# A change to a kernel

A Trainium2 kernel in Tile. Each change is traced through the code before it is run; then its result is given, and at the end why.

## The inputs

From the reference program:

~~~python
D_MODEL = 1024
BATCH = 1
SEQ = 512
DEPTH = 1
HEAD_DIM = 64
NSA_HEADS = 8
NSA_KV_GROUPS = 2
NSA_HPG = NSA_HEADS // NSA_KV_GROUPS
NSA_WIDTH = NSA_HEADS * HEAD_DIM
NSA_KV_WIDTH = NSA_KV_GROUPS * HEAD_DIM
CMP_LEN = 32
CMP_STRIDE = 16
CMP_HIDDEN = 2 * HEAD_DIM
SLC_BLOCK = 64
SLC_TOPN = 16
WINDOW = 512
MOBA_HEADS = 8
MOBA_WIDTH = MOBA_HEADS * HEAD_DIM
MOBA_BLOCK = 256
MOBA_TOPK = 3
TOTAL_HEADS = NSA_HEADS + MOBA_HEADS
Q_CHUNK = 32
RMS_EPS = 1e-6
COL_WIDTHS = (NSA_WIDTH, 6 * NSA_KV_WIDTH, 3 * NSA_HEADS, NSA_WIDTH, 3 * MOBA_WIDTH, MOBA_WIDTH, 2 * D_MODEL)
IN_COLS = NSA_WIDTH + 6 * NSA_KV_WIDTH + 3 * NSA_HEADS + NSA_WIDTH + 3 * MOBA_WIDTH + MOBA_WIDTH + 2 * D_MODEL
kernel_name = 'hybrid_nsa_moba_gated_block'
_drawn_inputs = setup_inputs
def setup_inputs(seed: int = 0) -> dict:
    key = jax.random.key(seed)
    ks = jax.random.split(key, 13)
    def nrm(k, shape, s):
        return jax.random.normal(k, shape, jnp.float32) * s
    return {
        'x': nrm(ks[0], (BATCH, SEQ, D_MODEL), 1.0),
        'norm_pre': 1.0 + nrm(ks[1], (DEPTH, D_MODEL), 0.1),
        'w_in': nrm(ks[2], (DEPTH, D_MODEL, IN_COLS), D_MODEL ** -0.5),
        'cmp_pe_k': nrm(ks[3], (DEPTH, CMP_LEN, HEAD_DIM), 0.1),
        'cmp_w1_k': nrm(ks[4], (DEPTH, CMP_LEN, HEAD_DIM, CMP_HIDDEN), (CMP_LEN * HEAD_DIM) ** -0.5),
        'cmp_w2_k': nrm(ks[5], (DEPTH, CMP_HIDDEN, HEAD_DIM), CMP_HIDDEN ** -0.5),
        'cmp_pe_v': nrm(ks[6], (DEPTH, CMP_LEN, HEAD_DIM), 0.1),
        'cmp_w1_v': nrm(ks[7], (DEPTH, CMP_LEN, HEAD_DIM, CMP_HIDDEN), (CMP_LEN * HEAD_DIM) ** -0.5),
        'cmp_w2_v': nrm(ks[8], (DEPTH, CMP_HIDDEN, HEAD_DIM), CMP_HIDDEN ** -0.5),
        'w_branch_a': nrm(ks[9], (DEPTH, NSA_WIDTH, D_MODEL), NSA_WIDTH ** -0.5),
        'w_branch_b': nrm(ks[10], (DEPTH, MOBA_WIDTH, D_MODEL), MOBA_WIDTH ** -0.5),
        'w_o': nrm(ks[11], (DEPTH, D_MODEL, D_MODEL), D_MODEL ** -0.5),
        'norm_post': 1.0 + nrm(ks[12], (DEPTH, D_MODEL), 0.1),
    }
def setup_inputs(seed=0):
    import zlib
    import numpy as np
    out = dict(_drawn_inputs(seed))
    spreads = {}
    factors = {'cmp_pe_k': 8.0}
    for name, (base, spread) in spreads.items():
        noise = np.random.default_rng([zlib.crc32(name.encode()), seed]).standard_normal(out[name].shape)
        drawn = base * np.exp(spread * noise) if base else spread * noise
        out[name] = __import__('jax').numpy.asarray(drawn.astype(out[name].dtype))
    for name, factor in factors.items():
        out[name] = (out[name] * factor).astype(out[name].dtype)
    return out
~~~

## The kernel

This version passes the check below. Parts that the changes do not touch are left out, as marked.

~~~python
from contextlib import ExitStack
import numpy as np
import concourse.bass as bass
import concourse.tile as tile
from concourse import mybir
from concourse.masks import make_identity
from concourse._compat import with_exitstack
F32 = mybir.dt.float32
F32R = mybir.dt.float32r
AF = mybir.ActivationFunctionType
ALU = mybir.AluOpType
PSUM = bass.MemoryType.PSUM
T = 512
D = 1024
HD = 64
KT = D // 128
NT = T // 128
G, P = 2, 4
NB = 31
BIG = 1.0e30
EPS = 1e-6
C_QA, C_KC, C_KS, C_VS, C_KW, C_VW = 0, 512, 768, 896, 1024, 1152
C_ZA, C_QB, C_KB, C_VB, C_ZB, C_MG = 1304, 1816, 2328, 2840, 3352, 3864
SLOPES = [float(s) for s in (2.0 ** (-8.0 * np.arange(1, 17) / 16)).astype(np.float32)]
SL_A, SL_B = SLOPES[0::2], SLOPES[1::2]
PO = [0, 128, 384, 768]
TO = {0: 0, 2: 512, 3: 768, 1: 1024}
TQ0 = {0: 0, 1: 1, 2: 2, 3: 2}
@with_exitstack
def hybrid_block(ctx, tc, x, norm_pre, w_in, pe_k, w1_k, w2_k, pe_v, w1_v, w2_v,
# ... lines 31 to 33 left out
    norm_pre, norm_post = norm_pre[0], norm_post[0]
# ... lines 35 to 37 left out
    w2 = {"k": w2_k[0], "v": w2_v[0]}
    act, dve, pool, pe_eng = nc.scalar, nc.vector, nc.gpsimd, nc.tensor
    def enter(**kw):
        return ctx.enter_context(tc.tile_pool(**kw))
    const = enter(name="const", bufs=1)
    wraw = enter(name="wraw", bufs=2)
    wspl = enter(name="wspl", bufs=3)
    psum = enter(name="psum", bufs=2, space=PSUM)
    s4 = enter(name="s4", bufs=14)
    zp = enter(name="zp", bufs=4)
    small = enter(name="small", bufs=2)
    def ps(tag, name):
        return psum.tile([128, 512], F32, tag=tag, name=name)
    def s4tile(name):
        return s4.tile([128, 1024], F32R, tag="s4", name=name)
    mm = pe_eng.matmul
    def f(ap):
        return ap.bitcast(F32)
    def bc_row(v):
        return bass.AP(tensor=v.tensor, offset=v.offset, ap=[[0, 128], [1, D]])
    uh = const.tile([128, KT, T], F32R, name="uh")
    ul = const.tile([128, KT, T], F32R, name="ul")
    ident = const.tile([128, 128], F32, name="ident")
    make_identity(nc, ident)
    neghalf = const.tile([128, 1], F32, name="neghalf")
    pool.memset(neghalf, -0.5)
    def cols(c0, n):
        return w_in[:, c0:c0 + n].rearrange("(k p) c -> p k c", p=128)
    class Chunk:
        def __init__(self, name, load, pieces, gen):
            self.name, self.load, self.pieces, self.gen = name, load, pieces, gen
            self.raw, self.slots = None, {}
        def do_load(self):
            if self.raw is None:
                self.raw = wraw.tile([128, 2048], F32, tag="raw", name="raw_" + self.name)
                self.load(self.raw)
        def split_pieces(self, s):
            def get():
                if s not in self.slots:
                    self.slots[s] = wspl.tile([128, 4096 // 2], F32R, tag="ws", name=f"ws_{self.name}_{s}")
                return self.slots[s]
            res = []
            for fn in self.pieces(s):
                def go(fn=fn):
                    src, hi, lo = fn(self.raw, get())
                    act.activation(hi, src, AF.Copy)
                    dve.tensor_tensor(lo, src, f(hi), op=ALU.subtract)
                res.append(go)
            return res
    def std_pieces(s):
        def piece(k0):
            def fn(raw, slot):
                r = raw.rearrange("p (k c) -> p k c", k=8)[:, k0:k0 + 2, s * 128:(s + 1) * 128]
                v = slot.rearrange("p (h k c) -> p h k c", h=2, k=8)
                return r, v[:, 0, k0:k0 + 2], v[:, 1, k0:k0 + 2]
            return fn
        return [piece(k) for k in range(0, 8, 2)]
    def half_pieces(n):
        kk = 1024 // n
        def pieces(s):
            def piece(k):
                def fn(raw, slot):
                    r = raw.rearrange("p (k c) -> p k c", c=n)[:, s * kk + k]
                    v = slot.rearrange("p (h k c) -> p h k c", h=2, c=n)
                    return r, v[:, 0, k], v[:, 1, k]
                return fn
            return [piece(k) for k in range(kk)]
        return pieces
    def pair_pieces(s):
        def piece(k0):
            def fn(raw, slot):
                r = raw.rearrange("p (k g c) -> p k g c", k=8, g=2)[:, k0:k0 + 2, :, s * 64:(s + 1) * 64]
                v = slot.rearrange("p (h k g c) -> p h k g c", h=2, k=8, g=2)
                return r, v[:, 0, k0:k0 + 2], v[:, 1, k0:k0 + 2]
            return fn
        return [piece(k) for k in range(0, 8, 2)]
    def w1_pieces(s):
        def piece(k0):
            def fn(raw, slot):
                r = raw.rearrange("p (l e) -> p l e", l=16)[:, 8 * s + k0:8 * s + k0 + 2]
                v = slot.rearrange("p (l h e) -> p l h e", l=8, h=2)
                return r, v[:, k0:k0 + 2, 0], v[:, k0:k0 + 2, 1]
            return fn
        return [piece(k) for k in range(0, 8, 2)]
    def proj(slot, dst, kts=range(KT), rh=None, rl=None):
        rh, rl = rh or (lambda k: uh[:, k]), rl or (lambda k: ul[:, k])
        v = slot.rearrange("p (h k c) -> p h k c", h=2, k=8)
        kts = list(kts)
        for n, k in enumerate(kts):
            mm(dst, v[:, 0, k], rh(n), start=(n == 0), stop=False)
            mm(dst, v[:, 0, k], rl(n), start=False, stop=False)
            mm(dst, v[:, 1, k], rh(n), start=False, stop=(n == len(kts) - 1))
            yield 0.65
    def std_gen(name, evac):
        def gen(ch):
            for s in range(2):
                pt = ps("mm", f"mm_{name}_{s}")
                yield from proj(ch.slots[s], pt)
                evac(s, pt)
                yield "slot"
        return gen
    def load_std(c0):
        def load(raw):
            nc.sync.dma_start(raw.rearrange("p (k c) -> p k c", k=8), cols(c0, 256))
        return load
    def load_two(c0, c1):
        def load(raw):
            r = raw.rearrange("p (k g c) -> p k g c", k=8, g=2)
            nc.sync.dma_start(r[:, :, 0], cols(c0, 128))
            nc.sync.dma_start(r[:, :, 1], cols(c1, 128))
        return load
    qs, kst, klo, vst, zs, zpair = {}, {}, {}, {}, {}, {}
    def evac_q(name):
        def evac(pt):
            t = s4tile("q_" + name)
            qs[name] = t
            v = t.rearrange("p (s q) -> p s q", s=2)
            act.activation(v[0:64, 0], pt[0:64], AF.Copy, scale=-0.125)
            act.activation(v[64:128, 1], pt[64:128], AF.Copy, scale=-0.125)
            dve.scalar_tensor_tensor(v[64:128, 0], pt[0:64], -0.125, f(v[0:64, 0]),
                                     op0=ALU.mult, op1=ALU.subtract)
            dve.scalar_tensor_tensor(v[0:64, 1], pt[64:128], -0.125, f(v[64:128, 1]),
                                     op0=ALU.mult, op1=ALU.subtract)
        return evac
    def evac_k(name):
        def evac(pt):
            t = s4tile("k_" + name)
            l = small.tile([128, T], F32R, tag="klo", bufs=4, name="klo_" + name)
            kst[name], klo[name] = t, l
            v = t.rearrange("p (s q) -> p s q", s=2)
            act.activation(v[0:64, 0], pt[0:64], AF.Copy)
            act.activation(v[64:128, 1], pt[64:128], AF.Copy)
            dve.tensor_tensor(l[0:64], pt[0:64], f(v[0:64, 0]), op=ALU.subtract)
            dve.tensor_tensor(l[64:128], pt[64:128], f(v[64:128, 1]), op=ALU.subtract)
            dve.tensor_copy(v[64:128, 0], v[0:64, 0])
            dve.tensor_copy(v[0:64, 1], v[64:128, 1])
        return evac
    def evac_z(idx):
        def evac(pt):
            sg = small.tile([128, T], F32, tag="ev", name=f"sg_{idx}")
            act.activation(sg, pt, AF.Tanh, scale=0.5)
            if idx % 2 == 0:
                zpair[0] = zp.tile([128, 1024], F32, tag="z", name=f"z_{idx}")
            z = zpair[0][:, (idx % 2) * 512:(idx % 2) * 512 + 512]
            zs[idx] = z
            dve.scalar_tensor_tensor(z, sg, 1.0, pt, op0=ALU.add, op1=ALU.mult)
        return evac
    def run(g):
        for _ in g:
            pass
    k2T = {}
    def evac_c(kv):
        def evac(pt):
            t = early.tile([128, 2, 256], F32, name="k2T_" + kv)
            k2T[kv] = t
            v = pt.rearrange("p (t r) -> p t r", r=2)
            act.activation(t[0:64, 0], v[0:64, :, 0], AF.Copy)
            dve.tensor_copy(t[64:128, 0], v[0:64, :, 1])
            act.activation(t[0:64, 1], v[64:128, :, 0], AF.Copy)
            dve.tensor_copy(t[64:128, 1], v[64:128, :, 1])
        return evac
    def w1_gen(kv):
        def gen(ch):
            bh, bl = blk[kv]
            pt = ps("mm", "mm_w1_" + kv)
            for s in range(2):
                v = ch.slots[s].rearrange("p (l e) -> p l e", l=8)
                for l in range(8):
                    lp = 8 * s + l
                    mm(pt[:62, 0:256], bh[:, lp], v[:, l], start=(lp == 0), stop=False)
                    mm(pt[:62, 0:256], bl[:, lp], v[:, l], start=False, stop=(lp == 15))
                    yield 0.22
                yield "slot"
            compress_tail(kv, pt)
        return gen
    def load_w1(kv):
        def load(raw):
            nc.sync.dma_start(raw.rearrange("p (l e) -> p l e", l=16),
                              w1[kv].rearrange("(l r) d e -> (r d) l e", r=2))
        return load
    def vb_gen(c):
        def gen(ch):
            banks = [ps("mm", f"mm_vb{c}_{b}") for b in range(2)]
            for s in range(2):
# ... lines 222 to 249 left out
    def load_pair(c0, c):
        def load(raw):
            r = raw.rearrange("p (k g c) -> p k g c", k=8, g=2)
            for g in range(G):
                nc.sync.dma_start(r[:, :, g], cols(c0 + g * 256 + c * 128, 128))
        return load
    def two_evacs(a, b):
        return lambda s, pt: (a, b)[s](pt)
    mst, mparts, ysp, gtile = {}, {}, {}, {}
    def load_ab(c):
        def load(raw):
            r = raw.rearrange("p (k c) -> p k c", k=8)
            wa = w_a[:, c * 256:c * 256 + 256].rearrange("(g k d) c -> g d k c", g=2, k=4)
            for g in range(2):
                nc.sync.dma_start(r[g * 64:(g + 1) * 64, 0:4], wa[g])
            nc.sync.dma_start(r[:, 4:8], w_b[:, c * 256:c * 256 + 256].rearrange("(k p) c -> p k c", p=128))
        return load
    def gate_evac(which, c):
        def evac(s, pt):
            if s == 0:
                gtile[which] = s4.tile([128, 1024], F32, tag="s4", name=f"g{which}_{c}")
            g = gtile[which][:, s * 512:(s + 1) * 512]
            act.activation(g, pt, AF.Tanh, scale=0.5)
            mparts[which, 2 * c + s] = g
        return evac
    def ab_gen(c):
        def gen(ch):
            for s in range(2):
# ... lines 278 to 288 left out
                if m < 4:
                    t = zp.tile([128, 1024], F32R, tag="z", name=f"m_{m}")
                else:
                    t = (s4 if m < 6 else mp).tile([128, 1024], F32R, tag="s4" if m < 6 else f"m{m}", name=f"m_{m}")
                t = t.rearrange("p (h q) -> p h q", h=2)
                mst[m] = t
                act.activation(t[:, 0], ga, AF.Copy)
                dve.tensor_tensor(t[:, 1], ga, f(t[:, 0]), op=ALU.subtract)
                yield "slot"
        return gen
    def load_wo(n, h):
        def load(raw):
            nc.sync.dma_start(raw.rearrange("p (k c) -> p k c", k=4),
                              w_o[h * 512:(h + 1) * 512, n * 512:(n + 1) * 512]
                              .rearrange("(k p) c -> p k c", p=128))
        return load
    def sel(ch, a, b):
        return Chunk(ch, a, std_pieces, b)
    early_chunks = [
        sel("kcvc", load_std(C_KC), std_gen("kcvc", two_evacs(evac_c("k"), evac_c("v")))),
        sel("ksw", load_two(C_KS, C_KW), std_gen("ksw", two_evacs(evac_k("ks"), evac_k("kw")))),
    ]
    for kv in "kv":
        early_chunks.append(Chunk("w1" + kv, load_w1(kv), w1_pieces, w1_gen(kv)))
    for c in range(2):
        early_chunks.append(Chunk(f"qa{c}", load_pair(C_QA, c), pair_pieces,
                                  std_gen(f"qa{c}", two_evacs(evac_q(f"a{2 * c}"), evac_q(f"a{2 * c + 1}")))))
    za = [Chunk(f"za{c}", load_pair(C_ZA, c), pair_pieces,
# ... lines 317 to 326 left out
    merge_chunks = [ga[0], gb[0], ga[1], gb[1], ab[0], ga[2], gb[2], ab[1], ga[3], gb[3], ab[2], ab[3]]
    wo0_banks = []
    wo1 = {}
    def wo0_gen(h):
        def gen(ch):
            for s in range(2):
                v = ch.slots[s].rearrange("p (h k c) -> p h k c", h=2, k=2)
                for k in range(2):
                    kk = 4 * h + 2 * s + k
                    for tt in range(NT):
                        if kk == 0:
                            wo0_banks.append(ps("st"[tt // 2], f"wo0_{tt}"))
                        a = slice(tt * 128, tt * 128 + 128)
                        o = wo0_banks[tt]
                        mm(o, mst[kk][:, 0, a], v[:, 0, k], start=(kk == 0), stop=False)
                        mm(o, mst[kk][:, 0, a], v[:, 1, k], start=False, stop=False)
                        mm(o, mst[kk][:, 1, a], v[:, 0, k], start=False, stop=(kk == KT - 1))
                        yield 0.65
                yield "slot"
        return gen
    def wo1_gen(h):
        def gen(ch):
            wo1[h] = (ch.slots[0], ch.slots[1])
            yield 0.0
        return gen
    end_chunks = [Chunk(f"wo0{h}", load_wo(0, h), half_pieces(512), wo0_gen(h)) for h in range(2)]
    stream = early_chunks + fill_chunks + merge_chunks + end_chunks
    pos = {c.name: i for i, c in enumerate(stream)}
    state = {"done": -1}
    def stream_gen():
        for i, ch in enumerate(stream):
            for j in (i, i + 1, i + 2):
                if j < len(stream) and (j <= i + 1 or True):
                    if j == i + 2:
                        continue
                    stream[j].do_load()
            if i == 0:
                for s in range(2):
                    for go in ch.split_pieces(s):
                        go()
            nxt = stream[i + 1] if i + 1 < len(stream) else None
            todo = nxt.split_pieces(0) if nxt else []
            s = 0
            for y in ch.gen(ch):
                if y == "slot":
                    for go in todo:
                        go()
                    todo = []
                    if s == 0 and nxt:
                        todo = nxt.split_pieces(1)
                    s += 1
                else:
                    yield y
                    if todo:
                        todo.pop(0)()
            if i + 2 < len(stream):
                stream[i + 2].do_load()
            state["done"] = i
            yield 0.0
    sg = stream_gen()
    def fill(us):
        while us > 0 and (state["done"] < pos["gb1"] or state.get("open")):
            try:
                us -= next(sg)
            except StopIteration:
                return
    def drain_to(name):
        while state["done"] < pos[name]:
            try:
                next(sg)
            except StopIteration:
                return
    early_cm = tc.tile_pool(name="early", bufs=1)
    early = early_cm.__enter__()
    def rstd_of(ss, r, eps):
        dve.tensor_scalar(r, ss, 1.0 / D, eps, op0=ALU.mult, op1=ALU.add)
        pool.tensor_tensor(r, r, neghalf, op=ALU.pow)
    xt = []
    for tt in range(NT):
        t = early.tile([128, D], F32, name=f"x_{tt}")
        (nc.sync if tt % 2 == 0 else nc.scalar).dma_start(t, x[tt * 128:(tt + 1) * 128])
        xt.append(t)
        if tt == 0:
            npre = early.tile([128, D], F32, name="npre")
            nc.scalar.dma_start(npre, bc_row(norm_pre))
        if tt == 1:
            ra = early.tile([128, KT, 280], F32, name="ra")
            nc.sync.dma_start(ra[:, :, 0:128], cols(C_VS, 128))
            nc.sync.dma_start(ra[:, :, 128:280], cols(C_VW, 152))
    wa_hl = early.tile([128, 2, KT, 280], F32R, name="wa_hl")
    gates = const.tile([128, NT, 24], F32, name="gates")
    for tt in range(NT):
        a = slice(tt * 128, tt * 128 + 128)
        sq = s4.tile([128, D], F32, tag="s4", name=f"sq_{tt}")
        ss = early.tile([128, 1], F32, name=f"ss_{tt}")
        r = early.tile([128, 1], F32, name=f"rs_{tt}")
        act.activation(sq, xt[tt], AF.Square, accum_out=ss)
        rstd_of(ss, r, EPS)
        dve.scalar_tensor_tensor(xt[tt], xt[tt], r, npre, op0=ALU.mult, op1=ALU.mult)
        for hlf in range(2):
            pt = ps("t", f"ut_{tt}_{hlf}")
            for k in range(4):
                kk = 4 * hlf + k
                pe_eng.transpose(pt[:, k * 128:(k + 1) * 128], xt[tt][:, kk * 128:(kk + 1) * 128], ident)
            pv = pt.rearrange("p (k t) -> p k t", k=4)
            hi = uh[:, 4 * hlf:4 * hlf + 4, a]
            act.activation(hi, pv, AF.Copy)
            dve.tensor_tensor(ul[:, 4 * hlf:4 * hlf + 4, a], pv, f(hi), op=ALU.subtract)
        if tt == 0:
            for k in range(0, KT, 2):
                act.activation(wa_hl[:, 0, k:k + 2], ra[:, k:k + 2], AF.Copy)
                dve.tensor_tensor(wa_hl[:, 1, k:k + 2], ra[:, k:k + 2], f(wa_hl[:, 0, k:k + 2]), op=ALU.subtract)
    vst["slc"], vst["win"] = s4tile("v_slc"), s4tile("v_win")
    for tt in range(NT):
        a = slice(tt * 128, tt * 128 + 128)
        pt = ps("s", f"pa_{tt}")
        for k in range(KT):
            mm(pt[:, 0:280], uh[:, k, a], wa_hl[:, 0, k], start=(k == 0), stop=False)
            mm(pt[:, 0:280], uh[:, k, a], wa_hl[:, 1, k], start=False, stop=False)
            mm(pt[:, 0:280], ul[:, k, a], wa_hl[:, 0, k], start=False, stop=(k == KT - 1))
        for n, key in enumerate(("slc", "win")):
            src = pt[:, n * 128:(n + 1) * 128].rearrange("p (h d) -> p h d", h=2)
            dst = vst[key].rearrange("p (t h w d) -> p t h w d", t=4, h=2, w=2)
            act.activation(dst[:, tt, :, 0], src, AF.Copy)
            dve.tensor_tensor(dst[:, tt, :, 1], src, f(dst[:, tt, :, 0]), op=ALU.subtract)
        act.activation(gates[:, tt], pt[:, 256:280], AF.Tanh, scale=0.5)
        pool.tensor_scalar(gates[:, tt], gates[:, tt], 0.5, 0.5, op0=ALU.mult, op1=ALU.add)
    early_cm.__exit__(None, None, None)
    early_cm = tc.tile_pool(name="early2", bufs=1)
    early = early_cm.__enter__()
    kcs = const.tile([128, 2, 32], F32R, name="kcs")
    kcl = const.tile([128, 2, 32], F32R, name="kcl")
    pool.memset(f(kcs), 0.0)
    pool.memset(f(kcl), 0.0)
    vcs = const.tile([128, 2, 128], F32R, name="vcs")
    blk, pe2, w2t = {}, {}, {}
    for kv in "kv":
        p16 = early.tile([16, 128], F32, name="p16_" + kv)
        nc.gpsimd.dma_start(p16, pe[kv].rearrange("(l r) d -> l (r d)", r=2))
        w2t[kv] = early.tile([128, 2, 64], F32, name="w2_" + kv)
        for i in range(2 if kv == "k" else 1):
            nc.gpsimd.dma_start(w2t[kv][:, i], w2[kv])
        pt = ps("t", "ps_pe_" + kv)
        pe_eng.transpose(pt[:, 0:16], p16, ident[0:16, 0:16])
        pe2[kv] = early.tile([128, 16], F32, name="pe2_" + kv)
        dve.tensor_copy(pe2[kv], pt[:, 0:16])
    def build_blocks(kv):
        b = early.tile([128, 16, 62], F32, tag="blk", bufs=2, name="blk_" + kv)
        bh = early.tile([128, 16, 62], F32R, name="blkh_" + kv)
        bl = early.tile([128, 16, 62], F32R, name="blkl_" + kv)
        src = k2T[kv].rearrange("p g (n l) -> p l g n", l=8)
        for h in range(2):
            o = b[:, 8 * h:8 * h + 8].rearrange("p l (g n) -> p l g n", g=2)
            dve.tensor_tensor(o, src[:, :, :, h:h + NB],
                              pe2[kv][:, 8 * h:8 * h + 8, None, None].to_broadcast([128, 8, 2, NB]), op=ALU.add)
        act.activation(bh, b, AF.Copy)
        dve.tensor_tensor(bl, b, f(bh), op=ALU.subtract)
        blk[kv] = (bh, bl)
    def compress_tail(kv, pt):
        h0 = early.tile([62, 128], F32, name="h0_" + kv)
        h1 = early.tile([62, 128], F32, name="h1_" + kv)
        act.activation(h0, pt[:62, 0:128], AF.Copy)
        dve.tensor_tensor(h0, pt[:62, 128:256], h0, op=ALU.add)
        act.activation(h1, h0, AF.Tanh, scale=0.5)
        dve.scalar_tensor_tensor(h0, h1, 1.0, h0, op0=ALU.add, op1=ALU.mult)
        ph = ps("t", "ph_" + kv)
        pe_eng.transpose(ph[:, 0:62], h0, ident[0:62, 0:62])
        if kv == "k":
            hT = early.tile([128, 62], F32, name="hT")
            dve.tensor_scalar(hT, ph[:, 0:62], 0.5, None, op0=ALU.mult)
            pk = ps("t", "pk")
            mm(pk[:, 0:62], w2t["k"].rearrange("p a b -> p (a b)"), hT, start=True, stop=True)
            src = pk[:, 0:62].rearrange("p (g n) -> p g n", g=2)
            act.activation(kcs[:, :, 0:NB], src, AF.Copy)
            dve.tensor_tensor(kcl[:, :, 0:NB], src, f(kcs[:, :, 0:NB]), op=ALU.subtract)
        else:
            hr = early.tile([128, 2, 4, 32], F32, name="hr")
            pool.memset(hr, 0.0)
            src = ph[:, 0:62].rearrange("p (g n) -> p g n", g=2)
            for r4 in range(4):
                dve.tensor_scalar(hr[:, :, r4, 0:NB], src, 0.5, None, op0=ALU.mult)
            pv = ps("t", "pv")
            for g in range(G):
                mm(pv[:, g * 64:(g + 1) * 64], hr[:, g].rearrange("p a b -> p (a b)"), w2t["v"][:, 0],
                   start=True, stop=True)
            src = pv[:, 0:128].rearrange("p (g d) -> p g d", g=2)
            act.activation(vcs[:, :, 0:64], src, AF.Copy)
            dve.tensor_tensor(vcs[:, :, 64:128], src, f(vcs[:, :, 0:64]), op=ALU.subtract)
    drain_to("kcvc")
    build_blocks("k")
# ... lines 517 to 519 left out
    att_cm = tc.tile_pool(name="att", bufs=1)
    att = att_cm.__enter__()
    dbase = att.tile([128, T], F32, name="dbase")
    pool.iota(dbase, pattern=[[-1, T]], base=384, channel_multiplier=1, allow_small_or_imprecise_dtypes=True)
    pool.affine_select(out=dbase, in_=dbase, pattern=[[-1, T]], compare_op=ALU.is_ge, fill=BIG,
                       base=384, channel_multiplier=1)
    distc = att.tile([128, NT, 32], F32, name="distc")
    pool.iota(distc, pattern=[[128, NT], [-16, 32]], base=-31, channel_multiplier=1,
              allow_small_or_imprecise_dtypes=True)
    pool.affine_select(out=distc, in_=distc, pattern=[[128, NT], [-16, 32]], compare_op=ALU.is_ge, fill=BIG,
                       base=-31, channel_multiplier=1)
    pool.memset(distc[:, :, NB:32], BIG)
    pth = [att.tile([128, 1408], F32R, name=f"pth{i}") for i in range(2)]
    ptl = [att.tile([128, 1408], F32R, name=f"ptl{i}") for i in range(2)]
    for t in pth + ptl:
        pool.memset(f(t[:, TO[3]:TO[3] + 128]), 0.0)
    pch, pcl, csc = {}, {}, {}
    def cmp_scores(g):
        sp = ps("s", f"sc_{g}")
        r = slice(64 * g, 64 * g + 64)
        for i in range(NT):
            for p in range(P):
                q = qs[f"a{p}"][:, g * 512 + i * 128:g * 512 + i * 128 + 128]
                o = sp[:, i * 128 + p * 32:i * 128 + p * 32 + 32]
                mm(o, q, kcs[:, g], start=True, stop=False)
                mm(o, q[r], kcl[r, g], start=False, stop=True)
        both = s4.tile([128, 1024], F32, tag="s4", name=f"sc_{g}")
        bias, sc = both[:, 0:512], both[:, 512:1024]
        b = bias.rearrange("p (i h n) -> p i h n", i=4, h=4)
        for p in range(P):
            pool.tensor_scalar(b[:, :, p], distc, SL_A[4 * g + p], None, op0=ALU.mult)
        s3 = sc.rearrange("p (a n) -> p a n", n=32)
        dve.tensor_tensor(sc, sp, bias, op=ALU.add)
        st = small.tile([128, 2, 16], F32, tag="cst", name=f"cst_{g}")
        dve.tensor_reduce(st[:, 0], s3, axis=mybir.AxisListType.X, op=ALU.min)
        dve.tensor_scalar(st[:, 0], st[:, 0], 1e20, None, op0=ALU.min)
        dve.tensor_tensor(s3, s3, st[:, 0, :, None].to_broadcast([128, 16, 32]), op=ALU.subtract)
        act.activation(sc, sc, AF.Exp, scale=-1.0)
        dve.tensor_reduce(st[:, 1], s3, axis=mybir.AxisListType.X, op=ALU.add)
        dve.tensor_scalar(st[:, 1], st[:, 1], 1e-30, None, op0=ALU.max)
        dve.reciprocal(st[:, 1], st[:, 1])
        dve.tensor_tensor(st[:, 1].rearrange("p (i h) -> p i h", i=4), st[:, 1].rearrange("p (i h) -> p i h", i=4),
                          gates[:, :, 4 * g:4 * g + 4], op=ALU.mult)
        dve.tensor_tensor(s3, s3, st[:, 1, :, None].to_broadcast([128, 16, 32]), op=ALU.mult)
        csc[g] = sc
    def cmp_transpose(g):
        sc = csc[g]
        tp = ps("t", f"tc_{g}")
        for i in range(NT):
            pe_eng.transpose(tp[:, i * 128:(i + 1) * 128], sc[:, i * 128:(i + 1) * 128], ident)
        h = att.tile([128, T], F32R, name=f"pch_{g}")
        l = att.tile([128, T], F32R, name=f"pcl_{g}")
        act.activation(h, tp, AF.Copy)
        dve.tensor_tensor(l, tp, f(h), op=ALU.subtract)
        pch[g], pcl[g] = h, l
    biases = {}
    def bias_of(key, slope):
        if key not in biases:
            t = att.tile([128, T], F32, tag="bias", bufs=2, name=f"bias_{key}")
            pool.tensor_scalar(t, dbase, slope, None, op0=ALU.mult)
            biases.clear()
            biases[key] = t
        return biases[key]
    pstate = {}
    def qk_part(u, i):
        un = units[u]
        if i == NT - 1:
            pt_ = att.tile([128, 1280], F32, tag="p", bufs=2, name=f"p_{u}")
            st = small.tile([128, 2, 4], F32, tag="st", bufs=3, name=f"st_{u}")
# ... lines 589 to 592 left out
        h = un["half"]
        r = slice(64 * h, 64 * h + 64)
        sp = ps("s", f"s_{u}_{i}")
        q = qs[un["q"]][:, h * 512 + i * 128:h * 512 + i * 128 + 128]
        mm(sp[:, 0:nn], q, kst[un["k"]][:, h * 512:h * 512 + nn], start=True, stop=False)
        mm(sp[:, 0:nn], q[r], klo[un["k"]][r, 0:nn], start=False, stop=True)
        pp = pt_[:, PO[i]:PO[i] + n]
        dve.tensor_tensor_reduce(pp, sp[:, 0:n], bias[:, 384 - 128 * i:512], 1.0, 3.0e38, ALU.add, ALU.min,
                                 st[:, 0, i:i + 1])
        act.activation(pp, pp, AF.Exp, bias=st[:, 0, i:i + 1], scale=-1.0, accum_out=st[:, 1, i:i + 1])
    def norm_part(u):
        un = units[u]
        pt_, st, _ = pstate[u]
        r = st[:, 1]
        dve.tensor_scalar(r, r, 1e-30, None, op0=ALU.max)
        dve.reciprocal(r, r)
        if un["gate"] is not None:
            dve.tensor_tensor(r, r, gates[:, :, un["gate"]], op=ALU.mult)
        for i in range(NT - 1, -1, -1):
            pp = pt_[:, PO[i]:PO[i] + 128 * (i + 1)]
            (dve if i >= 2 else pool).tensor_scalar(pp, pp, st[:, 1, i:i + 1], None, op0=ALU.mult)
    def t_part(u, bank):
        pt_ = pstate[u][0]
        h, l = pth[u % 2], ptl[u % 2]
        tp = ps("t", f"t_{u}_{bank}")
        if bank == 0:
            blocks, c0 = [(0, i) for i in range(4)], TO[0]
# ... lines 620 to 629 left out
    def pv_part(u):
        un = units[u]
        first, last = un["first"], un["last"]
# ... lines 633 to 644 left out
        for j in range(NT):
            q0 = TQ0[j]
            n = 512 - 128 * q0
            mm(o[:, q0 * 128:512], v[:, j, vh], h[:, TO[j]:TO[j] + n], start=(first and j == 0), stop=False)
            mm(o[:, q0 * 128:512], v[:, j, vh], l[:, TO[j]:TO[j] + n], start=False, stop=(last and j == 3))
        if last:
            zt, half = un["z"]
            mine, other = slice(64 * half, 64 * half + 64), slice(64 - 64 * half, 128 - 64 * half)
            t = small.tile([128, T], F32, tag="ev", name=f"ot_{u}")
            act.activation(t[mine], o[other], AF.Copy, scale=0.5)
            dve.scalar_tensor_tensor(t[mine], o[mine], 0.5, t[mine], op0=ALU.mult, op1=ALU.add)
            pool.tensor_tensor(zs[zt][mine], t[mine], zs[zt][mine], op=ALU.mult)
            if half == 1 and zt >= 4:
                split_y(zt - 4)
                split_y(zt)
    def split_y(zt):
        br, n = ("a", zt) if zt < 4 else ("b", zt - 4)
        y = s4tile(f"ys_{br}{n}")
        ysp[br, n] = y
        act.activation(y[:, 0:512], zs[zt], AF.Copy)
        dve.tensor_tensor(y[:, 512:1024], zs[zt], f(y[:, 0:512]), op=ALU.subtract)
    units = []
    for p in range(P):
        for g in range(G):
            for b, kk in ((1, "s"), (2, "w")):
                units.append(dict(q=f"a{p}", half=g, k="k" + kk, v=({"s": "slc", "w": "win"}[kk], g),
                                  slope=SL_A[4 * g + p], bias=f"a{g}{p}", gate=8 * b + 4 * g + p,
                                  cmp=(g, p), first=b == 1, last=b == 2, z=(p, g)))
    NA = len(units)
    for hb in range(8):
        t, h = divmod(hb, 2)
        units.append(dict(q=f"b{t}", half=h, k=f"b{t}", v=(f"b{t}", h), slope=SL_B[hb], bias=f"b{hb}",
                          gate=None, cmp=None, first=True, last=True, z=(4 + t, h)))
    NU = len(units)
    cmp_scores(0)
    def need(u):
        if u >= NA and (u - NA) % 2 == 0:
            drain_to(f"qkb{(u - NA) // 2}")
    per = [5.5 for s in range(NU + 2)]
    for s in range(NU + 2):
        f3 = per[s] / 3
        if s < NU:
            need(s)
            qk_part(s, 3)
            qk_part(s, 2)
        fill(f3)
        if s < NU:
            qk_part(s, 1)
# ... lines 693 to 696 left out
        if s in (1, 2):
            cmp_transpose(s - 1)
        fill(f3)
        if 0 <= s - 2:
            pv_part(s - 2)
        if 0 <= s - 1 < NU:
            t_part(s - 1, 0)
            t_part(s - 1, 1)
        fill(f3)
        if 0 <= s - 1 < NU:
            t_part(s - 1, 2)
    att_cm.__exit__(None, None, None)
    mp = enter(name="mp", bufs=1)
    npost = mp.tile([128, D], F32, name="npost")
    nc.scalar.dma_start(npost, bc_row(norm_post))
    wo1h = mp.tile([128, 2, KT, 512], F32R, name="wo1h")
    run(sg)
    for h in range(2):
        raw = wraw.tile([128, 2048], F32, tag="raw", name=f"raw_wo1{h}")
        load_wo(1, h)(raw)
        r = raw.rearrange("p (k c) -> p k c", k=4)
        for k in range(4):
            act.activation(wo1h[:, 0, 4 * h + k], r[:, k], AF.Copy)
            dve.tensor_tensor(wo1h[:, 1, 4 * h + k], r[:, k], f(wo1h[:, 0, 4 * h + k]), op=ALU.subtract)
    for tt in range(NT):
        a = slice(tt * 128, tt * 128 + 128)
        xr = wraw.tile([128, 2048], F32, tag="raw", name=f"xr_{tt}")[:, 0:D]
        nc.sync.dma_start(xr, x[a])
        o0 = wo0_banks[tt]
        ss = small.tile([128, 4], F32, tag="ss", name=f"sso_{tt}")
        sq = small.tile([128, T], F32, tag="ev", name=f"sqo_{tt}")
        act.activation(sq, o0, AF.Square, accum_out=ss[:, 0:1])
        o1 = ps(("mm", "o")[tt % 2], f"wo1_{tt}")
        for k in range(KT):
            mm(o1, mst[k][:, 0, a], wo1h[:, 0, k], start=(k == 0), stop=False)
            mm(o1, mst[k][:, 0, a], wo1h[:, 1, k], start=False, stop=False)
            mm(o1, mst[k][:, 1, a], wo1h[:, 0, k], start=False, stop=(k == KT - 1))
        sq = small.tile([128, T], F32, tag="ev", name=f"sqp_{tt}")
        act.activation(sq, o1, AF.Square, accum_out=ss[:, 1:2])
        dve.tensor_tensor(ss[:, 2:3], ss[:, 0:1], ss[:, 1:2], op=ALU.add)
        rstd_of(ss[:, 2:3], ss[:, 3:4], 4.0 * EPS)
        for n, o in enumerate((o0, o1)):
            c = slice(n * 512, n * 512 + 512)
            res = small.tile([128, T], F32, tag="ev", name=f"res_{tt}_{n}")
            dve.scalar_tensor_tensor(res, o, ss[:, 3:4], npost[:, c], op0=ALU.mult, op1=ALU.mult)
            dve.tensor_tensor(xr[:, c], res, xr[:, c], op=ALU.add)
            nc.sync.dma_start(out[a, c], xr[:, c])
_INS = ['x', 'norm_pre', 'w_in', 'cmp_pe_k', 'cmp_w1_k', 'cmp_w2_k', 'cmp_pe_v', 'cmp_w1_v', 'cmp_w2_v',
        'w_branch_a', 'w_branch_b', 'w_o', 'norm_post']
_OUTS = [((1, 512, 1024), 'float32')]
def kernel(**inputs):
    import numpy as _np
    import concourse.bacc as _bacc
    import concourse.tile as _tile
    from concourse import mybir as _mybir
    from concourse.bass_utils import run_bass_kernel_spmd as _run
    nc = _bacc.Bacc("TRN2", target_bir_lowering=False, num_devices=1)
    arrays, args = {}, []
    for name in _INS:
        a = _np.ascontiguousarray(inputs[name])
        arrays[f"in_{name}_dram"] = a
        args.append(nc.dram_tensor(f"in_{name}_dram", a.shape, _mybir.dt.from_np(a.dtype), kind="ExternalInput").ap())
    for i, (shape, dtype) in enumerate(_OUTS):
        dt = _mybir.dt.from_np(_np.dtype(dtype))
        args.append(nc.dram_tensor(f"out_{i}_dram", shape, dt, kind="ExternalOutput").ap())
# ... lines 762 to 767 left out
~~~

## The check

Each version is built for the chip and then run in the instruction-level simulator with its race detector on. The run must end, and the outputs must be finite and agree with the reference within bounds. A version can fail by a data race, a semaphore race, a deadlock, NaN or inf, wrong values, a read of memory that it has not written, or a refusal by the build. The simulator fills memory that was never written with NaN and refuses most reads of bytes that still belong to an earlier tile. Tile gives a tile its slot at its first write; tiles of one tag take their slots in the order in which the code first writes them, while other ready work may be reordered; a deadlock over slots is found when the kernel is built.

## Change 1, to the kernel above

~~~diff
--- before.py
+++ after.py
@@ -360,10 +360,6 @@
                     if j == i + 2:
                         continue
                     stream[j].do_load()
-            if i == 0:
-                for s in range(2):
-                    for go in ch.split_pieces(s):
-                        go()
             nxt = stream[i + 1] if i + 1 < len(stream) else None
             todo = nxt.split_pieces(0) if nxt else []
             s = 0
@@ -401,56 +397,159 @@
     def rstd_of(ss, r, eps):
         dve.tensor_scalar(r, ss, 1.0 / D, eps, op0=ALU.mult, op1=ALU.add)
         pool.tensor_tensor(r, r, neghalf, op=ALU.pow)
-    xt = []
-    for tt in range(NT):
-        t = early.tile([128, D], F32, name=f"x_{tt}")
-        (nc.sync if tt % 2 == 0 else nc.scalar).dma_start(t, x[tt * 128:(tt + 1) * 128])
-        xt.append(t)
-        if tt == 0:
-            npre = early.tile([128, D], F32, name="npre")
-            nc.scalar.dma_start(npre, bc_row(norm_pre))
-        if tt == 1:
-            ra = early.tile([128, KT, 280], F32, name="ra")
-            nc.sync.dma_start(ra[:, :, 0:128], cols(C_VS, 128))
-            nc.sync.dma_start(ra[:, :, 128:280], cols(C_VW, 152))
+    warm = const.tile([128, 1], F32, name="warm")
+    act.activation(warm, neghalf, AF.Exp)
+    xt = [early.tile([128, D], F32, name=f"x_{tt}") for tt in range(NT)]
+    npre = early.tile([128, D], F32, name="npre")
+    ra = early.tile([128, KT, 280], F32, name="ra")
     wa_hl = early.tile([128, 2, KT, 280], F32R, name="wa_hl")
     gates = const.tile([128, NT, 24], F32, name="gates")
-    for tt in range(NT):
+    def load_x(tt, parts=1):
+        w = D // parts
+        for c in range(0, D, w):
+            nc.sync.dma_start(xt[tt][:, c:c + w], x[tt * 128:(tt + 1) * 128, c:c + w])
+    def load_ra(h):
+        k = slice(4 * h, 4 * h + 4)
+        nc.sync.dma_start(ra[:, k, 0:128], cols(C_VS, 128)[:, k])
+        nc.sync.dma_start(ra[:, k, 128:280], cols(C_VW, 152)[:, k])
+    load_x(0, 2)
+    nc.sync.dma_start(npre, bc_row(norm_pre))
+    load_x(1)
+    load_ra(0)
+    load_ra(1)
+    load_x(2)
+    load_x(3)
+    stream[0].do_load()
+    cvt = {}
+    for kv in "kv":
+        t = s4.tile([128, 1024], F32, tag="s4", name="cv_" + kv)
+        cvt[kv] = t
+        nc.sync.dma_start(t[0:16, 0:128], pe[kv].rearrange("(l r) d -> l (r d)", r=2))
+        for i in range(2 if kv == "k" else 1):
+            nc.sync.dma_start(t[:, 128 + 64 * i:192 + 64 * i], w2[kv])
+    rs, up, sss = {}, {}, {}
+    def x_stats(tt, parts=1):
+        sq = s4.tile([128, D], F32, tag="s4", name=f"sq_{tt}")
+        ss = early.tile([128, 2], F32, name=f"ss_{tt}")
+        rs[tt] = early.tile([128, 1], F32, name=f"rs_{tt}")
+        w = D // parts
+        for n in range(parts):
+            act.activation(sq[:, n * w:n * w + w], xt[tt][:, n * w:n * w + w], AF.Square, accum_out=ss[:, n:n + 1])
+        sss[tt] = ss
+        if parts == 2:
+            dve.tensor_tensor(ss[:, 0:1], ss[:, 0:1], ss[:, 1:2], op=ALU.add)
+            x_stats_r(tt)
+    def x_stats_act(tt):
+        x_stats(tt)
+    def x_stats_r(tt):
+        rstd_of(sss[tt][:, 0:1], rs[tt], EPS)
+    def x_scale(tt, h):
+        c = slice(512 * h, 512 * h + 512)
+        dve.scalar_tensor_tensor(xt[tt][:, c], xt[tt][:, c], rs[tt], npre[:, c], op0=ALU.mult, op1=ALU.mult)
+    def x_transpose(tt, h):
+        pt = ps("to"[h], f"ut_{tt}_{h}")
+        for k in range(4):
+            kk = 4 * h + k
+            pe_eng.transpose(pt[:, k * 128:(k + 1) * 128], xt[tt][:, kk * 128:(kk + 1) * 128], ident)
+        hi = uh[:, 4 * h:4 * h + 4, tt * 128:tt * 128 + 128]
+        up[tt, h] = (pt.rearrange("p (k t) -> p k t", k=4), hi)
+        act.activation(hi, up[tt, h][0], AF.Copy)
+    def x_low(tt, h):
+        pv, hi = up[tt, h]
+        dve.tensor_tensor(ul[:, 4 * h:4 * h + 4, tt * 128:tt * 128 + 128], pv, f(hi), op=ALU.subtract)
+    def wa_hi(k):
+        act.activation(wa_hl[:, 0, k:k + 2], ra[:, k:k + 2], AF.Copy)
+    def wa_lo(k):
+        dve.tensor_tensor(wa_hl[:, 1, k:k + 2], ra[:, k:k + 2], f(wa_hl[:, 0, k:k + 2]), op=ALU.subtract)
+    vst["slc"], vst["win"] = s4tile("v_slc"), s4tile("v_win")
+    apt = {}
+    def a_mm(tt, parts):
         a = slice(tt * 128, tt * 128 + 128)
-        sq = s4.tile([128, D], F32, tag="s4", name=f"sq_{tt}")
-        ss = early.tile([128, 1], F32, name=f"ss_{tt}")
-        r = early.tile([128, 1], F32, name=f"rs_{tt}")
-        act.activation(sq, xt[tt], AF.Square, accum_out=ss)
-        rstd_of(ss, r, EPS)
-        dve.scalar_tensor_tensor(xt[tt], xt[tt], r, npre, op0=ALU.mult, op1=ALU.mult)
-        for hlf in range(2):
-            pt = ps("t", f"ut_{tt}_{hlf}")
-            for k in range(4):
-                kk = 4 * hlf + k
-                pe_eng.transpose(pt[:, k * 128:(k + 1) * 128], xt[tt][:, kk * 128:(kk + 1) * 128], ident)
-            pv = pt.rearrange("p (k t) -> p k t", k=4)
-            hi = uh[:, 4 * hlf:4 * hlf + 4, a]
-            act.activation(hi, pv, AF.Copy)
-            dve.tensor_tensor(ul[:, 4 * hlf:4 * hlf + 4, a], pv, f(hi), op=ALU.subtract)
-        if tt == 0:
-            for k in range(0, KT, 2):
-                act.activation(wa_hl[:, 0, k:k + 2], ra[:, k:k + 2], AF.Copy)
-                dve.tensor_tensor(wa_hl[:, 1, k:k + 2], ra[:, k:k + 2], f(wa_hl[:, 0, k:k + 2]), op=ALU.subtract)
-    vst["slc"], vst["win"] = s4tile("v_slc"), s4tile("v_win")
-    for tt in range(NT):
-        a = slice(tt * 128, tt * 128 + 128)
-        pt = ps("s", f"pa_{tt}")
-        for k in range(KT):
-            mm(pt[:, 0:280], uh[:, k, a], wa_hl[:, 0, k], start=(k == 0), stop=False)
-            mm(pt[:, 0:280], uh[:, k, a], wa_hl[:, 1, k], start=False, stop=False)
-            mm(pt[:, 0:280], ul[:, k, a], wa_hl[:, 0, k], start=False, stop=(k == KT - 1))
+        if tt not in apt:
+            apt[tt] = ps("s", f"pa_{tt}")
+        pt = apt[tt]
+        for n in parts:
+            u, h = ((uh, 0), (ul, 0), (uh, 1))[n]
+            for k in range(KT):
+                mm(pt[:, 0:280], u[:, k, a], wa_hl[:, h, k], start=(n == 0 and k == 0), stop=(n == 2 and k == KT - 1))
+    def a_views(tt):
         for n, key in enumerate(("slc", "win")):
-            src = pt[:, n * 128:(n + 1) * 128].rearrange("p (h d) -> p h d", h=2)
             dst = vst[key].rearrange("p (t h w d) -> p t h w d", t=4, h=2, w=2)
-            act.activation(dst[:, tt, :, 0], src, AF.Copy)
-            dve.tensor_tensor(dst[:, tt, :, 1], src, f(dst[:, tt, :, 0]), op=ALU.subtract)
-        act.activation(gates[:, tt], pt[:, 256:280], AF.Tanh, scale=0.5)
+            yield apt[tt][:, n * 128:(n + 1) * 128].rearrange("p (h d) -> p h d", h=2), dst[:, tt, :, 0], dst[:, tt, :, 1]
+    def a_evac_act(tt):
+        for src, hi, lo in a_views(tt):
+            act.activation(hi, src, AF.Copy)
+        act.activation(gates[:, tt], apt[tt][:, 256:280], AF.Tanh, scale=0.5)
         pool.tensor_scalar(gates[:, tt], gates[:, tt], 0.5, 0.5, op0=ALU.mult, op1=ALU.add)
+    def a_evac_dve(tt):
+        for src, hi, lo in a_views(tt):
+            dve.tensor_tensor(lo, src, f(hi), op=ALU.subtract)
+    first = [p for sl in range(2) for p in stream[0].split_pieces(sl)]
+    both = (0, 1)
+    wt = ps("mm", "warmup")
+    def keep_warm(n):
+        for _ in range(n):
+            mm(wt[:, 0:128], ident, ident, start=True, stop=True)
+    with tc.manual_schedule():
+        keep_warm(13)
+        x_stats(0, 2)
+        for h in both:
+            x_scale(0, h)
+        for h in both:
+            x_transpose(0, h)
+        keep_warm(8)
+        wa_hi(0)
+        x_stats_act(1)
+        for h in both:
+            x_low(0, h)
+        wa_lo(0)
+        x_stats_r(1)
+        wa_hi(2)
+        wa_hi(4)
+        wa_hi(6)
+        for h in both:
+            x_scale(1, h)
+        a_mm(0, (0, 1))
+        wa_lo(2)
+        wa_lo(4)
+        wa_lo(6)
+        for h in both:
+            x_transpose(1, h)
+        x_stats_act(2)
+        a_mm(0, (2,))
+        for h in both:
+            x_low(1, h)
+        x_stats_r(2)
+        x_stats_act(3)
+        for h in both:
+            x_scale(2, h)
+        x_stats_r(3)
+        a_mm(1, (0, 1, 2))
+        for h in both:
+            x_transpose(2, h)
+        a_evac_act(0)
+        a_evac_dve(0)
+        for h in both:
+            x_low(2, h)
+        for h in both:
+            x_scale(3, h)
+        a_mm(2, (0, 1))
+        for h in both:
+            x_transpose(3, h)
+        for h in both:
+            x_low(3, h)
+        a_mm(2, (2,))
+        a_evac_act(1)
+        a_evac_dve(1)
+        a_mm(3, (0, 1, 2))
+        for p in first[:4]:
+            p()
+        a_evac_act(2)
+        a_evac_dve(2)
+        for p in first[4:]:
+            p()
+        a_evac_act(3)
+        a_evac_dve(3)
     early_cm.__exit__(None, None, None)
     early_cm = tc.tile_pool(name="early2", bufs=1)
     early = early_cm.__enter__()
@@ -461,14 +560,11 @@
     vcs = const.tile([128, 2, 128], F32R, name="vcs")
     blk, pe2, w2t = {}, {}, {}
     for kv in "kv":
-        p16 = early.tile([16, 128], F32, name="p16_" + kv)
-        nc.gpsimd.dma_start(p16, pe[kv].rearrange("(l r) d -> l (r d)", r=2))
-        w2t[kv] = early.tile([128, 2, 64], F32, name="w2_" + kv)
-        for i in range(2 if kv == "k" else 1):
-            nc.gpsimd.dma_start(w2t[kv][:, i], w2[kv])
+        t = cvt[kv]
+        w2t[kv] = t[:, 128:256].rearrange("p (a b) -> p a b", a=2)
         pt = ps("t", "ps_pe_" + kv)
-        pe_eng.transpose(pt[:, 0:16], p16, ident[0:16, 0:16])
-        pe2[kv] = early.tile([128, 16], F32, name="pe2_" + kv)
+        pe_eng.transpose(pt[:, 0:16], t[0:16, 0:128], ident[0:16, 0:16])
+        pe2[kv] = t[:, 256:272]
         dve.tensor_copy(pe2[kv], pt[:, 0:16])
     def build_blocks(kv):
         b = early.tile([128, 16, 62], F32, tag="blk", bufs=2, name="blk_" + kv)
@@ -543,6 +639,7 @@
                 o = sp[:, i * 128 + p * 32:i * 128 + p * 32 + 32]
                 mm(o, q, kcs[:, g], start=True, stop=False)
                 mm(o, q[r], kcl[r, g], start=False, stop=True)
+                fill(0.6 if p % 2 else 0.0)
         both = s4.tile([128, 1024], F32, tag="s4", name=f"sc_{g}")
         bias, sc = both[:, 0:512], both[:, 512:1024]
         b = bias.rearrange("p (i h n) -> p i h n", i=4, h=4)
@@ -720,26 +817,33 @@
             dve.tensor_tensor(wo1h[:, 1, 4 * h + k], r[:, k], f(wo1h[:, 0, 4 * h + k]), op=ALU.subtract)
     for tt in range(NT):
         a = slice(tt * 128, tt * 128 + 128)
-        xr = wraw.tile([128, 2048], F32, tag="raw", name=f"xr_{tt}")[:, 0:D]
+        two = wraw.tile([128, 2048], F32, tag="raw", name=f"xr_{tt}")
+        xr = two[:, 0:D]
         nc.sync.dma_start(xr, x[a])
-        o0 = wo0_banks[tt]
         ss = small.tile([128, 4], F32, tag="ss", name=f"sso_{tt}")
-        sq = small.tile([128, T], F32, tag="ev", name=f"sqo_{tt}")
-        act.activation(sq, o0, AF.Square, accum_out=ss[:, 0:1])
-        o1 = ps(("mm", "o")[tt % 2], f"wo1_{tt}")
-        for k in range(KT):
-            mm(o1, mst[k][:, 0, a], wo1h[:, 0, k], start=(k == 0), stop=False)
-            mm(o1, mst[k][:, 0, a], wo1h[:, 1, k], start=False, stop=False)
-            mm(o1, mst[k][:, 1, a], wo1h[:, 0, k], start=False, stop=(k == KT - 1))
-        sq = small.tile([128, T], F32, tag="ev", name=f"sqp_{tt}")
-        act.activation(sq, o1, AF.Square, accum_out=ss[:, 1:2])
-        dve.tensor_tensor(ss[:, 2:3], ss[:, 0:1], ss[:, 1:2], op=ALU.add)
-        rstd_of(ss[:, 2:3], ss[:, 3:4], 4.0 * EPS)
-        for n, o in enumerate((o0, o1)):
+        r = ss[:, 3:4]
+        scaled = []
+        for n in range(2):
+            if n == 0:
+                o = wo0_banks[tt]
+            else:
+                o = ps(("mm", "o")[tt % 2], f"wo1_{tt}")
+                for k in range(KT):
+                    mm(o, mst[k][:, 0, a], wo1h[:, 0, k], start=(k == 0), stop=False)
+                    mm(o, mst[k][:, 0, a], wo1h[:, 1, k], start=False, stop=False)
+                    mm(o, mst[k][:, 1, a], wo1h[:, 0, k], start=False, stop=(k == KT - 1))
+            sq = small.tile([128, T], F32, tag="ev", name=f"sqo_{tt}_{n}")
+            act.activation(sq, o, AF.Square, accum_out=ss[:, n:n + 1])
+            t = two[:, D + n * 512:D + n * 512 + 512]
+            dve.tensor_tensor(t, o, npost[:, n * 512:n * 512 + 512], op=ALU.mult)
+            scaled.append(t)
+            if n == 0:
+                dve.tensor_scalar(ss[:, 2:3], ss[:, 0:1], 1.0 / D, 4.0 * EPS, op0=ALU.mult, op1=ALU.add)
+        dve.scalar_tensor_tensor(r, ss[:, 1:2], 1.0 / D, ss[:, 2:3], op0=ALU.mult, op1=ALU.add)
+        pool.tensor_tensor(r, r, neghalf, op=ALU.pow)
+        for n in range(2):
             c = slice(n * 512, n * 512 + 512)
-            res = small.tile([128, T], F32, tag="ev", name=f"res_{tt}_{n}")
-            dve.scalar_tensor_tensor(res, o, ss[:, 3:4], npost[:, c], op0=ALU.mult, op1=ALU.mult)
-            dve.tensor_tensor(xr[:, c], res, xr[:, c], op=ALU.add)
+            dve.scalar_tensor_tensor(xr[:, c], scaled[n], r, xr[:, c], op0=ALU.mult, op1=ALU.add)
             nc.sync.dma_start(out[a, c], xr[:, c])
 _INS = ['x', 'norm_pre', 'w_in', 'cmp_pe_k', 'cmp_w1_k', 'cmp_w2_k', 'cmp_pe_v', 'cmp_w1_v', 'cmp_w2_v',
         'w_branch_a', 'w_branch_b', 'w_o', 'norm_post']
~~~

### Trace

1. The hunks, in the diff's order.
   - `stream_gen` loses the split of chunk 0 (tag `ws`, 3 slots).
   - The start is rewritten: `warm` in `const`; all loads on `nc.sync`; `cv_k`/`cv_v` in tag `s4` (14 slots); `ss_*` widened to [128,2]; the transposes in tags `t` and `o`; a PSUM tile `warmup` in `mm`; a block under `tc.manual_schedule()`; the matmul terms reordered; chunk 0 split inside that block.
   - `p16`, `w2_*`, `pe2_*` become columns 0:128, 128:256 and 256:272 of the `cv` tiles.
   - `cmp_scores` calls `fill(0.6 if p % 2 else 0.0)`.
   - The output tail scales by `npost` into `two[:, 1024:2048]` and computes the norm differently.

2. Does chunk 0 still have weights? `stream[0].do_load()` writes `raw_kcvc`. `first` holds 2 × 4 closures; `get()` creates `ws_kcvc_0` at `first[0]` and `ws_kcvc_1` at `first[4]`. All eight run before `drain_to("kcvc")`. In `stream_gen`, `do_load` for i=0 finds `self.raw` set and skips, and `proj(ch.slots[s], pt)` finds both keys. Two of three `ws` slots are used. This closes.

3. Statistics. For tile 0, `x_stats(0, 2)` writes ss columns 0 and 1 over 512 columns each, adds them, then runs `rstd_of`. For tiles 1 to 3 only column 0 is written, and `x_stats_r` reads `sss[tt][:, 0:1]`. Column 1 is not read there, so no unwritten byte is used. Each `x_stats_r(tt)` precedes `x_scale(tt, h)`: 1 before `wa_hi(2)`, 2 before `x_stats_act(3)`, 3 before `a_mm(1, ...)`.

4. Transpose banks. `x_transpose(tt,0)` uses tag `t`, and h=1 uses `o`, each with two slots. ut_2 needs ut_0's slot, whose last reader is `x_low(0, h)`, issued before. ut_3 needs ut_1's, read last by `x_low(1, h)`, also before. No order inside the manual block places the reader after the writer that waits for it.

5. Projection. Can `a_mm(0, (0, 1))` read unwritten `wa_hl`? Parts 0 and 1 use index 0 (hi); `wa_hi(0)`, 2, 4, 6 all precede. Part 2 uses index 1, after `wa_lo(0)`, 2, 4, 6. Start is at n=0,k=0 and stop at n=2,k=7, so 24 matmuls form one group: uh·hi + ul·hi + uh·lo, the same three terms. For tt=0 the group is split by `x_transpose(1, h)`, but those go to banks of `t` and `o`, while pa_0 is in `s`. The Trainium skill's PSUM page limits a `first_mm` clear to its own bank, so the partial sum stays.

6. Tag `s` slots: pa_0 and pa_1 take both. pa_2's first write, `a_mm(2, (0, 1))`, follows `a_evac_act(0)` and `a_evac_dve(0)`; pa_3's follows the evacuation of pa_1. For tt=2, ul comes from `x_low(2, h)`, before `a_mm(2, ...)`; for tt=3 from `x_low(3, h)`, before `a_mm(3, ...)`. No slot cycle.

7. Warm-up. `mm(wt[:, 0:128], ident, ident, start=True, stop=True)` is fp32 into 512 bytes of one bank, with `ident` written by `make_identity`. Nothing reads `wt`; it holds one of two `mm` slots and ends before chunk 0's matmuls. `warm` reads `neghalf`, set by `pool.memset`. Both are legal. The pool's arithmetic touches SBUF only.

8. The `cv` tiles. The transpose reads `t[0:16, 0:128]`, exactly the DMA's region. `w2t["k"]` uses 128:256, written by two DMAs of 64 columns. For v only 128:192 is written; the only read is `w2t["v"][:, 0]`, that range. `pe2` at 256:272 is written by `dve.tensor_copy` before `build_blocks`. Do the slots recycle under a live reader? s4 holds cv 2, sq 4, v 2 = 8, then k 2 and q 4 as the sq tiles go; at most 14 even if none had gone. They are tracked tiles, so reuse waits for `compress_tail`.

9. Space, since SBUF is nearly full, in bytes per partition with 32-byte padding.
   - const: 16384+16384+512+32+32+384+256+256+1024 = 35264.
   - wraw 16384, wspl 24576, s4 57344, zp 16384.
   - small: 8192+4096+256+96+64 = 12704.
   - These make 162656.
   - early: 16384+4096+8960+17920+256 = 47616, total 210272.
   - att: 2048+512+22528+8192+4096+10240 = 47616, the same total.
   - The Trainium skill's SBUF page leaves about 208 KiB = 212992. The growth is 32 bytes (`warm`) and about 2,600 remain. `early2` shrinks.

10. `fill` inside `cmp_scores`. p=1 and 3 in four i trips give 8 calls, each taking about one 0.65 step: half a chunk per g, one chunk in all. The call follows each pair's stop, so no group is open in `sp`. Stream matmuls before gb1 use `mm` where printed; wo0, which uses `s` and `t`, is behind the limit `state["done"] < pos["gb1"]`. Part of `vb_gen` and the call site of `cmp_scores(1)` are left out.

11. Can that advance exhaust s4? At `cmp_scores(0)`: v 2, k 2, q 4 = 8 are live, plus `sc_0`, `sc_1`. They leave four for the stream, and `cmp_transpose` at s=1,2 frees the sc tiles. Late, around the first `split_y` (s=19), fill has given about 59×1.95+10.4 = 125 units, 12 chunks. If ten fill chunks precede the merge, roughly one or two gate tiles are live beside v 3, q/k 6, ys 2: 13 of 14. Near the end, 8 ys plus 4 gates is 12 once `pv_part(23)` releases its inputs. This fits, but the chunk list is partly left out, so it closes only by estimate.

12. Tail. `ss[:, 2:3]` = ss0/D + 4·EPS, and r = ss1/D + that, then the power −0.5: the former formula. `t` has one PSUM input, `o`; `npost` is SBUF. `two` is 2048 wide: xr in 0:1024, t in 1024:1536 and 1536:2048, disjoint. Output is scaled·r + xr, the former product in another order. Both `wo0_banks[tt]` and `o` have their readers before later reuse. `nc.sync` stores follow the DVE write by tracked dependency.

13. Weighing. No certain fault appears. The operands, written ranges and groups close by `first`, `wa_lo(6)` and `x_low`. The riskiest new access is the stream's s4 tile taken early by `fill(0.6 ...)`, closed by the slots freed at `cmp_transpose(s - 1)` and after the A units. The manual block's order is free of backward waits. The forecast is a pass, with a slot deadlock as the residual.

Verdict before the run: it passes the check (chance of passing: 80 in 100).

### Result

The version passed the check.

## Why change 1 passed

A near version deadlocked:

~~~text
DeadlockException: Deadlock detected!
Tile raw_w1k_480 (needed by I-481, InstDMACopy from kernel.py::215) is waiting for a slot of tag 'raw' of pool 'wraw' (bufs=2); all of that tag's slots are held by raw_kcvc_108, raw_ksw_399.
Tile pa_2_281 (needed by I-282, InstMatmult from kernel.py::474) is waiting for a slot of tag 's' of pool 'psum' (bufs=2); all of that tag's slots are held by pa_0_180, pa_1_236.
If the tiles on a line above must be live at the same time, raise bufs= for their tag or give some of them another tag.
  line 858, in kernel: with _tile.TileContext(nc) as tc:
~~~

From that version to this one (the hunks that bear on the fault; 2 others are left out):

~~~diff
--- before.py
+++ after.py
@@ -529,4 +529,5 @@
             x_transpose(2, h)
         a_evac_act(0)
+        a_evac_dve(0)
         for h in both:
             x_low(2, h)
@@ -539,5 +540,4 @@
             x_low(3, h)
         a_mm(2, (2,))
-        a_evac_dve(0)
         a_evac_act(1)
         a_evac_dve(1)
~~~

The place most easily broken is the rotation of PSUM tag `s` (pool `psum`, `bufs=2`) inside `with tc.manual_schedule():`. `a_mm(0, (0, 1))` and `a_mm(1, (0, 1, 2))` give both slots to pa_0 and pa_1. The first write of pa_2, in `a_mm(2, (0, 1))`, needs pa_0 released, so none of its readers may stand, on its own engine, behind work that depends on that write. Here `a_evac_act(0)` and `a_evac_dve(0)` are both written before it.

The near version put `a_evac_dve(0)` after `a_mm(2, (2,))`. Its `dve.tensor_tensor(lo, src, f(hi), ...)` still had to read pa_0, while that read stood on DVE behind `x_low(3, h)`, which needs `x_transpose(3, h)`, written on PE behind the matmuls waiting for the slot. The message says this: pa_2_281, needed by I-282, waits on tag `s`, held by pa_0_180 and pa_1_236. The `raw` line is likely a consequence: raw_kcvc_108 is still read by the `first` pieces, which stand behind the blocked `a_mm(2, ...)`.

The deciding rule comes from the code's order and the message: in this block no reader of a tile may stand, on its own engine, behind work that depends on the write that reuses its slot. That the manual block keeps the written order is inferred from its name and this deadlock. In the kernel before the change each `pa_{tt}` was fully evacuated in its own loop trip. The near deadlock gives no program. The added `fill` and the new tail passed in the simulator; a chip was not run.

The trace in hindsight. The forecast was right. Step 6 decided it: pa_2's first write "follows `a_evac_act(0)` and `a_evac_dve(0)`", and pa_3's follows pa_1's evacuation. Step 10 is false in "Stream matmuls before gb1 use `mm` where printed": `compress_tail`, run by `w1_gen`, has `pk = ps("t", "pk")` and `pv = ps("t", "pv")`, both matmul outputs. The byte sums in step 9 recount to 210272 with about 2,600 left. Steps 10 and 11 rest on left-out lines, step 11 also on an estimated chunk count; the pass settles their doubt about slots. Step 13 ranked the `s4` tile as riskiest, whereas the near version failed on tag `s`.

To carry over. When a loop is unrolled by hand into a `manual_schedule` block, list for each PSUM tag the first write of tile n+bufs and check that every reader of tile n, the low-part subtraction included, is written before it.
